# A change to a kernel

A Trainium2 kernel in raw Bass. Each change is traced through the code before it is run; then its result is given, and at the end why.

## The inputs

From the reference program:

~~~python
D_MODEL = 1024
BATCH = 1
SEQ = 512
DEPTH = 1
D_A = D_MODEL
K_A = 3
D_B = D_MODEL
K_B = 31
N_MEM = 256
N_HEADS = 4
HEAD_DIM = D_MODEL // N_HEADS
D_ATT = N_HEADS * HEAD_DIM
N_BRANCH = 3
D_FF = 2816
K_F = 3
EPS = 1e-6
IN_SPLITS = (3 * D_A, 3 * D_A + 2 * D_B, 3 * D_A + 2 * D_B + D_ATT)
D_IN = 3 * D_A + 2 * D_B + D_ATT + N_BRANCH * D_MODEL
N_MIXERS = 4
NEG = -1e30
BIG = 1e30
T5_BUCKETS = 32
T5_MAX_DIST = 128
ATTN_HEADS = 16
HEAD_DIM_2 = D_MODEL // ATTN_HEADS
KV_HEADS = 4
GQA = ATTN_HEADS // KV_HEADS
Q_BLOCK = 128
SWA_WINDOW = 128
RWKV_HEAD = 64
RWKV_HEADS = D_MODEL // RWKV_HEAD
RWKV_LORA_W = 64
RWKV_LORA_A = 64
RWKV_GN_EPS = 64e-5
NSA_CMP_LEN = 32
NSA_CMP_STRIDE = 16
NSA_CMP_HIDDEN = 128
NSA_SEL_LEN = 64
NSA_TOPK = 16
NSA_WINDOW = 512
NSA_SEL_QCHUNK = 64
LRU_WIDTH = 1280
LRU_BLOCKS = 16
LRU_BLOCK = LRU_WIDTH // LRU_BLOCKS
LRU_C = 8.0
CONV_WIDTH = 4
_drawn_inputs = setup_inputs
def setup_inputs(seed=0):
    out = dict(first_inputs(seed))
    for name, value in second_inputs(seed + 1).items():
        if name != "x":
            out[name + "_2"] = value
    return out
def setup_inputs(seed=0):
    import zlib
    import numpy as np
    out = dict(_drawn_inputs(seed))
    spreads = {}
    factors = {'norm_mix_g': 2.859,
     'norm_mem_g': 8.0,
     'b_gate': 8.0,
     'conv_b_bias': 4.177,
     'ln_b_g': 7.733,
     'ln_b_b': 8.0,
     'norm_ffn_g': 4.333,
     'norm_final_g': 2.913,
     'norm_g_2': 5.023,
     'a_sinks_2': 33.825}
    for name, (base, spread) in spreads.items():
        noise = np.random.default_rng([zlib.crc32(name.encode()), seed]).standard_normal(out[name].shape)
        drawn = base * np.exp(spread * noise) if base else spread * noise
        out[name] = __import__('jax').numpy.asarray(drawn.astype(out[name].dtype))
    for name, factor in factors.items():
        out[name] = (out[name] * factor).astype(out[name].dtype)
    return out
~~~

## The kernel

This version passes the check below. Parts that the changes do not touch are left out, as marked.

~~~python
from contextlib import ExitStack
import concourse.bass as bass
from concourse import mybir
F32 = mybir.dt.float32
F32R = mybir.dt.float32r
I32 = mybir.dt.int32
ALU = mybir.AluOpType
ACT = mybir.ActivationFunctionType
AX_X = mybir.AxisListType.X
P = 128
SEQ = 512
D = 1024
KT = D // P
MEM = 256
TAPS = 31
F_TILES = 22
HEADS_A, HEADS_B, KV_B = 4, 16, 4
# ... lines 18 to 20 left out
UNIT = KT * P
SLOTS = 4
# ... lines 23 to 33 left out
R_Z = 50
R_LAST = 52
ROUNDS = 54
# ... lines 37 to 43 stand in the diff
CONV_SHORT = (6, 0, 2, 6, 0, 3)
CONV_A = (6, 5)
CONV_ENDS = 3
LN_MEAN = 4
LN_CENTRE = {5: (0, 1), 6: (2, 3), 7: (4, 5), 8: (6, 7)}
LN_TOTAL = 9
LN_ROOT = 10
LN_TILES = {11: (0, 1), 12: (2, 3), 13: (4, 5), 14: (6, 7)}
# ... lines 52 to 65 stand in the diff
        def sb(name, shape, dt, kb=None):
            n = 4
            for v in shape[1:]:
                n *= v
            if kb is None:
                at = TEMPS + top[0]
                top[0] += (n + 31) // 32 * 32
            else:
                at = int(kb * 1024)
            return nc.alloc_sbuf_tensor_at(name, shape, dt, offset=base + at)
        TEMPS = 185 * 1024
        def sem(name):
            return ctx.enter_context(nc.semaphore(name))
        w_raw = sb("w_raw", [P, SLOTS, UNIT], F32, 0)
        raw = [w_raw[:, s, :] for s in range(SLOTS)]
        w_high = sb("w_high", [P, SLOTS, UNIT], F32R, 16)
        w_low = sb("w_low", [P, SLOTS, UNIT], F32R, 32)
# ... lines 83 to 85 left out
        x_in = sb("x_in", [P, KT, SEQ], F32, 97)
# ... lines 87 to 89 left out
        mem_high = sb("mem_high", [P, KT, MEM], F32R, 113)
        mem_low = sb("mem_low", [P, KT, MEM], F32R, 121)
        o_low = sb("o_low", [P, KT, SEQ], F32R, 113)
        ya_high = sb("ya_high", [P, KT, SEQ], F32R, 129)
        ya_low = sb("ya_low", [P, KT, SEQ], F32R, 145)
# ... lines 95 to 100 stand in the diff
        v_low = sb("v_low", [P, 2, D], F32R, 169)
        k_high = ya_low[:, :, 0:MEM]
        k_low = ya_low[:, :, MEM:2 * MEM]
        merged = sb("merged", [P, KT, SEQ], F32, 161)
# ... lines 105 to 111 stand in the diff
        xg_high = sb("xg_high", [P, KT, SEQ], F32R, 145)
        xg_low = sb("xg_low", [P, KT, SEQ], F32R, 161)
        rstd_ffn = sb("rstd_ffn", [P, SEQ], F32, 177)
        x2 = sb("x2", [P, KT, SEQ], F32, 48)
        bias = sb("bias", [P, HEADS_B, P], F32, 113)
# ... lines 117 to 128 left out
        probs = sb("probs", [P, 4, 2 * P], F32, 177)
# ... lines 130 to 133 left out
        par = sb("par", [P, N_PARAMS], F32)
# ... lines 135 to 140 left out
        convs = sb("convs", [P, 2, SEQ], F32)
        conv_acc, conv_sum = convs[:, 0, :], convs[:, 1, :]
        sw_probs_t.append(convs)
        part = sb("part", [P, 2, SEQ], F32)
        square_at = (TEMPS + top[0]) / 1024
        square = sb("square", [P, 2, SEQ], F32)
        sum_sq = sb("sum_sq", [P, SEQ], F32)
        stat_col = sb("stat_col", [P, 8], F32)
# ... lines 149 to 156 left out
        short_c = gate[:, 0, :]
        short_t = gate[:, 1, :]
        short_y = square[:, 0, :]
# ... lines 160 to 169 stand in the diff
        v_diff = sb("v_diff", [P, 3, 2 * P], F32, square_at + 2)
        ones, ident = ones_sb[:, :], ident_sb[:, :]
        def col(name, j):
            return par[:, bass.ds(j + PARAMS[name], 1)]
        acc = ctx.enter_context(nc.psum_tensor("acc", [P, SLOTS, SEQ], F32))
        side = ctx.enter_context(nc.psum_tensor("side", [P, 4, SEQ], F32))
# ... lines 176 to 182 stand in the diff
        weight_low = sem("weight_low")
        unit_done = sem("unit_done")
        taken = [sem(f"result_taken{s}") for s in range(SLOTS)]
        x_landed = [sem(f"x_landed{i}") for i in range(4)]
        x_again = sem("x_again")
# ... lines 188 to 196 stand in the diff
        zeros_set = sem("zeros_set")
        no_keys_set = sem("no_keys_set")
        squared = sem("squared")
        square_added = sem("square_added")
        sum_cleared = sem("sum_cleared")
        stat_done = sem("stat_done")
        stat_read = sem("stat_read")
        total_read = sem("total_read")
# ... lines 205 to 209 left out
        act_high = sem("act_high")
        act_low = sem("act_low")
# ... lines 212 to 248 left out
        tables_landed = sem("tables_landed")
        strip_done = sem("strip_done")
        strip_ready = sem("strip_ready")
        strip_stored = sem("strip_stored")
# ... lines 253 to 299 left out
        def uses(m, s):
            if not isinstance(m, int) or m < R_QKV:
                return m
# ... lines 303 to 308 stand in the diff
            if not isinstance(n, int) or n > 0:
                eng.wait_ge(s, n)
# ... lines 311 to 316 left out
        def take_window(act, it):
            p, n = it // 4, it % 4
            act.wait_ge(sw_pv, it + 1)
            act.activation(o2[:, 4 * p:4 * p + 4, n * P:(n + 1) * P],
                           acc[:, 2, :].rearrange("p (r c) -> p r c", r=4), ACT.Copy).then_inc(sw_out, 1)
# ... lines 322 to 348 stand in the diff
                sp.wait_ge(result_ready, t + 1)
                sp.dma_start(out[t * P:(t + 1) * P, SEQ:D], result[:, t, SEQ:D]).then_inc(stored, 16)
            sp.wait_ge(stored, 16 * 8)
# ... lines 352 to 371 stand in the diff
            toeplitz = bass.AP(rows_dram, P - 1, [[row - 1, P], [2 * P, HEADS_B], [1, P]])
            pool.wait_ge(unit_done, 4 * R_QKV)
# ... lines 374 to 376 left out
            pool.dma_start(g_last_rows[:, :], bass.AP(rows_g.tensor, 0, [[0, P], [1, D]])).then_inc(rows_landed, 16)
            pool.wait_ge(rows_landed, 16)
        @block.scalar
        def _(act):
# ... lines 381 to 389 stand in the diff
                n = KT * norm + k
                for w in waits:
                    act.wait_ge(*w)
                at_least(act, square_added, n - 1)
                act.activation(square[:, k % 2, 0:width], src, ACT.Square).then_inc(squared, 1)
            def root(norm, n=SEQ // P):
                cols, _ = stats(norm, n)
                act.wait_ge(recip_done, norm + 3)
                act.activation(root_col[:, cols], stat_col[:, cols], ACT.Sqrt).then_inc(root_done, 1)
            def high_tiles(first, high, width):
                for k in range(KT):
                    act.wait_ge(scaled, first - KT + k + 1)
                    act.activation(high[:, k, :], part[:, k % 2, 0:width], ACT.Copy).then_inc(act_high, 1)
            def gate_of(m, half, bias_col=None):
                act.wait_ge(unit_done, 4 * m + (2 * half + 1))
                at_least(act, taken[2 * half + 1], m)
                act.activation(gate[:, half, :], acc[:, 2 * half, :], ACT.Sigmoid,
                               bias=0.0 if bias_col is None else bias_col).then_inc(taken[2 * half], 1)
# ... lines 408 to 473 stand in the diff
            for s in range(SLOTS):
                act.wait_ge(taken[s], 2)
            with act.Fori(R_LONG, R_Q) as m:
                for s in range(SLOTS):
                    ahead(m, s)
                    if s % 2 == 1:
                        gate_of(m, s // 2)
                        j = 2 * m + (s // 2 - 2 * R_LONG)
                        act.activation(k_high[:, j, :], k_mem[:, j, :], ACT.Copy).then_inc(key_high, 1)
            act.wait_ge(key_low, KT)
            for b in range(2):
                act.activation(v_high[:, b, :], v_mem[:, b, :], ACT.Copy).then_inc(value_high, 1)
            with act.Fori(R_Q, R_SHORT) as m:
                for s in range(SLOTS):
                    ahead(m, s)
                    act.wait_ge(unit_done, 4 * m + (s + 1))
                    act.activation(q_high[:, 4 * m + (s - 4 * R_Q), :], acc[:, s, :], ACT.Copy,
# ... lines 491 to 496 stand in the diff
                        act.activation(probs[:, t, :], side[:, t // 2, MEM * (t % 2):MEM * (t % 2) + MEM], ACT.Exp,
                                       bias=small[:, 0, t:t + 1], accum_out=small[:, 1, t:t + 1])\
                           .then_inc(exp_done, 1)
                if stage == 4:
                    act.wait_ge(probs_turned, head + 1)
                    at_least(act, pv_done, head)
                    for b in range(2):
                        act.activation(probs_high[:, b, :], side[:, 2 + b, :], ACT.Copy).then_inc(turned_high, 1)
# ... lines 505 to 701 left out
        def _(pe):
# ... lines 703 to 719 left out
            def two(m, s, moving, ready, width=SEQ, between={}):
# ... lines 721 to 731 left out
                for i in range(2):
                    pe.wait_ge(weight_low, 4 * m + (s + i + 1))
                    for k in range(KT):
                        mm = pe.matmul(acc[:, s + i, 0:width], w_low[:, s + i, k * P:(k + 1) * P],
                                       moving[0][:, k, :], start=False, stop=k == KT - 1)
                    mm.then_inc(unit_done, 1)
            def rows(m, s, still, tiles, of=None):
# ... lines 739 to 742 left out
                for t in range(tiles) if of is None else of:
                    at = 2 * P * (t % half)
                    for k in range(KT):
                        for v, w in ((0, w_high), (0, w_low), (1, w_high)):
                            mm = pe.matmul(acc[:, s + t // half, at:at + 2 * P], still[v][:, k, t * P:(t + 1) * P],
                                           w[:, s:s + 2, k * P:(k + 1) * P], start=k == 0 and v == 0 and w is w_high,
                                           stop=k == KT - 1 and v == 1)
                if t == tiles - 1:
                    mm.then_inc(unit_done, 2)
# ... lines 752 to 765 stand in the diff
                cols, bank = stats(norm, width // P)
                for t in range(width // P):
                    mm = pe.transpose(side[:, bank, t * P:(t + 1) * P],
                                      root_col[:, cols][:, t:t + 1].broadcast_to((P, P)), ident)
# ... lines 770 to 781 stand in the diff
                pe.wait_ge(weight_high, i + 1)
                for w, v in ((w_high, 0), (w_high, 1), (w_low, 0)):
                    if w is w_low:
                        pe.wait_ge(weight_low, i + 1)
                    for k in range(KT):
                        mm = pe.matmul(acc[:, s, at:at + MEM], w[:, s, k * P:(k + 1) * P], memory[v][:, k, :],
                                       start=k == 0 and w is w_high and v == 0, stop=k == KT - 1 and w is w_low)
                mm.then_inc(unit_done, 1)
            def value_slab(g, i):
                m = R_KV + 2 + g
                pe.wait_ge(weight_high, 4 * m + i + 1)
                for o, w in ((mem_high, w_high), (mem_low, w_high), (mem_high, w_low)):
                    if w is w_low:
                        pe.wait_ge(weight_low, 4 * m + i + 1)
                    for c in range(2):
                        k = 2 * i + c
                        for t in range(2):
                            if g and k == 0 and o is mem_high and w is w_high:
                                pe.wait_ge(taken[2 + t], 2)
                            dst = acc[:, 2 + t, :] if g else side[:, t, :]
                            mm = pe.matmul(dst, o[:, k, t * P:(t + 1) * P], w[:, i, c * SEQ:(c + 1) * SEQ],
                                           start=k == 0 and o is mem_high and w is w_high,
# ... lines 804 to 827 stand in the diff
            for i in range(1, SLOTS):
                value_slab(0, i)
            for i in range(SLOTS):
                value_slab(1, i)
            two(R_LONG, 0, h, (act_low, KT))
# ... lines 833 to 837 left out
            def attend(head, stage):
                if stage == 0:
# ... lines 840 to 843 left out
                    for t in range(4):
                        for d in range(2):
                            for query, key in ((q_high, k_high), (q_high, k_low), (q_low, k_high)):
                                mm = pe.matmul(side[:, t // 2, MEM * (t % 2):MEM * (t % 2) + MEM],
# ... lines 848 to 913 left out
            def down_body(i):
                for e in range(12):
                    m, s = 3 * i + (R_DOWN + e // 4), e % 4
                    blocks = (range(0, 8), range(8, 15), range(15, 22))[e % 3]
                    if e < 3:
                        pe.wait_ge(ffn_low, blocks[-1] + 1)
# ... lines 920 to 928 stand in the diff
            total(N_FINAL, SEQ)
            pe.wait_ge(gained_added, KT)
            for t in range(SEQ // P):
                mm = pe.transpose(side[:, 2, t * P:(t + 1) * P], sum_gained[:, t * P:(t + 1) * P], ident)
            mm.then_inc(gained_stat, 1)
            product(R_QKV, 2, xn)
            pe.wait_ge(root2_done, 1)
            for t in range(SEQ // P):
                mm = pe.transpose(side[:, 2, t * P:(t + 1) * P], root_col[:, 4 + t:5 + t].broadcast_to((P, P)), ident)
            mm.then_inc(rstd2_ready, 1)
            product(R_QKV, 3, xn)
            pe.wait_ge(root_done, N_FINAL + 3)
            for t in range(SEQ // P):
                mm = pe.transpose(side[:, 3, t * P:(t + 1) * P], root_col[:, t:t + 1].broadcast_to((P, P)), ident)
# ... lines 943 to 1014 left out
            def last(k, t, half):
                s, bank = k % 4, last_bank(t, half)
                for o, w in ((o2_high, w_high), (o2_high, w_low), (o2_low, w_high)):
                    mm = pe.matmul(bank, o[:, k, t * P:(t + 1) * P], w[:, s, half * SEQ:(half + 1) * SEQ],
                                   start=False, stop=k == KT - 1 and o is o2_low)
                return mm
            for k in range(LAST_BY_TILE):
                pe.wait_ge(weight_low, 4 * R_LAST + k + 1)
                pe.wait_ge(gated_low, k + 1)
                for t in (2, 3, 0, 1):
# ... lines 1025 to 1031 left out
                    for half in range(2):
                        mm = last(k, t, half)
                mm.then_inc(unit_done, 1)
            pe.wait_ge(weight_low, 4 * R_LAST + KT)
            pe.wait_ge(gated_low, KT)
            for t in range(4):
                for half in range(2):
                    for k in range(LAST_BY_TILE, KT):
                        mm = last(k, t, half)
                    mm.then_inc(last_done, 1)
        @block.vector
        def _(dve):
            def take_low(m, s):
# ... lines 1045 to 1051 stand in the diff
            def clear_sum(n):
                dve.memset(sum_sq[:, :], 0.0).then_inc(sum_cleared, 1)
            def add_square(norm, k, slot, width=SEQ):
                n = k + KT * norm
                dve.wait_ge(squared, n + 1)
                at_least(dve, square_added, n)
                dve.wait_ge(sum_cleared, norm + 1)
                dve.tensor_tensor(sum_sq[:, 0:width], sum_sq[:, 0:width], square[:, slot, 0:width], ALU.add)\
                   .then_inc(square_added, 1)
            def add_rows(cols, bank, n):
                return dve.tensor_reduce(stat_col[:, cols], side[:, bank, 0:n * P].rearrange("p (t k) -> p t k", t=n),
                                         AX_X, ALU.add)
# ... lines 1064 to 1072 stand in the diff
                dve.reciprocal(stat_col[:, cols], stat_col[:, cols]).then_inc(recip_done, 1)
                if norm >= N_LN:
                    clear_sum(norm + 1)
            def scale_tile(first, k, src, gain, width):
                dve.scalar_tensor_tensor(part[:, k % 2, 0:width], src, col(gain, k), side[:, 3, 0:width],
                                         ALU.mult, ALU.mult).then_inc(scaled, 1)
            def low_tile(first, k, high, low, width):
                dve.wait_ge(act_high, first + k + 1)
                dve.tensor_tensor(low[:, k, :], part[:, k % 2, 0:width], high[:, k, :].bitcast(F32), ALU.subtract)\
                   .then_inc(act_low, 1)
            def scale_all(norm, first, src, gain, high, low, width):
                dve.wait_ge(rstd_ready, norm + 3)
# ... lines 1085 to 1091 left out
            def conv(tile, ops):
                for n in ops:
# ... lines 1094 to 1099 left out
                    w = col("long_w", TAPS * tile + (TAPS - 1 - shift))
                    if n == 0:
                        dve.wait_ge(taken[1 + 2 * (tile % 2)], R_LONG + tile // 2 + 1)
                        at_least(dve, conv_step, 32 * tile)
                        dve.tensor_scalar(conv_acc, long_u[:, tile, 0:SEQ], w, col("long_b", tile),
                                          ALU.mult, ALU.add).then_inc(conv_step, 1)
                    elif shift:
                        dve.wait_ge(conv_step, 32 * tile + n)
                        dve.scalar_tensor_tensor(conv_acc[:, shift:SEQ], long_u[:, tile, 1:SEQ + 1 - shift], w,
                                                 conv_acc[:, shift:SEQ], ALU.mult, ALU.add).then_inc(conv_step, 1)
                    else:
# ... lines 1111 to 1132 stand in the diff
            def add_mem_squares(c):
                dve.wait_ge(mem_squared, c + 1)
                at_least(dve, mem_added, c - 1)
                dve.tensor_tensor(sum_sq[:, :], sum_sq[:, :] if c > 1 else mem_sq[:, 0, :], mem_sq[:, c, :], ALU.add)\
                   .then_inc(mem_added, 1)
            def take_k(*tiles):
                for k in tiles:
                    dve.wait_ge(unit_done, 4 + k % 4 + 1)
                    dve.tensor_tensor(k_mem[:, k, :], acc[:, k % 4, MEM * (k // 4):MEM * (k // 4 + 1)], rstd_mem,
                                      ALU.mult).then_inc(taken[k % 4], 1)
            def x_tiles(*tiles):
# ... lines 1144 to 1192 stand in the diff
            def conv_by(n, at=[0]):
                for _ in range(n):
                    conv(at[0] // steps, [at[0] % steps])
                    at[0] += 1
# ... lines 1197 to 1411 left out
            def down_body(i):
                for e in range(12):
                    m, s, n = 3 * i + (R_DOWN + e // 4), e % 4, 4 * i + e // 3
                    ahead(m, s)
                    if e % 3 == 2:
# ... lines 1417 to 1424 left out
                        dve.wait_ge(act_high, 3 * KT + n + 1)
                        dve.scalar_tensor_tensor(xn_low[:, n, :], x2[:, n, :], gain2[:, n:n + 1],
                                                 xn_high[:, n, :].bitcast(F32), ALU.mult, ALU.subtract)\
                           .then_inc(act_low, 1)
            dve.wait_ge(ffn_mul, F_TILES)
            dve.memset(sum_gained, 0.0).then_inc(gained_cleared, 1)
            dve.wait_ge(gained_cleared, 1)
            g_final = par[:, PARAMS["g_final"]:PARAMS["g_final"] + KT]
# ... lines 1433 to 1440 stand in the diff
                dst, scale = (q2[:, k, :], 1.0 / 8) if k < KT else (k2[:, k - KT, :], 1.0)
                dve.scalar_tensor_tensor(dst, acc[:, k % 4, :], scale, rstd2, ALU.mult, ALU.mult)\
# ... lines 1443 to 1453 stand in the diff
            dve.wait_ge(gained_read, 1)
            dve.scalar_tensor_tensor(stat_col[:, 4:8], stat_col[:, 0:4], EPS * D, stat_col[:, 4:8],
                                     ALU.mult, ALU.add).then_inc(second_step, 1)
            dve.wait_ge(second_step, 1)
            dve.reciprocal(stat_col[:, 4:8], stat_col[:, 4:8]).then_inc(second_step, 1)
            dve.reciprocal(stat_col[:, 0:4], stat_col[:, 0:4]).then_inc(recip_done, 1)
# ... lines 1460 to 1588 left out
def distance_columns():
    import numpy as np
    exact, buckets, far = 16, 32, 128
    picks = np.zeros((buckets, 2 * P), np.float32)
    for i in range(2 * P):
        dist = (P - 1 - i) % WINDOW
        large = exact + int(np.float32(np.log(max(dist, 1) / exact)) / np.log(far / exact) * (buckets - exact)) \
            if dist >= exact else 0
        picks[dist if dist < exact else min(large, buckets - 1), i] = 1.0
    return picks
def kernel(**inputs):
# ... lines 1600 to 1624 left out
    weights = np.concatenate([
# ... lines 1626 to 1629 left out
        units(qkv), units(w_z), w_last.reshape(KT, P, D),
    ])
    def channels(t):
        return np.ascontiguousarray(t.reshape(-1, KT, P).transpose(2, 1, 0))
    def cols(t):
# ... lines 1635 to 1641 stand in the diff
        np.broadcast_to(a["a_sinks_2"][0].reshape(2, 2, 2, 2).transpose(0, 2, 1, 3).reshape(-1), (P, HEADS_B)),
    ], 1)
# ... lines 1644 to 1655 stand in the diff
    args = [nc.dram_tensor(n, v.shape, mybir.dt.from_np(v.dtype), kind="ExternalInput").ap()
            for n, v in arrays.items()]
    out = nc.dram_tensor("out", (SEQ, D), F32, kind="ExternalOutput").ap()
    build(nc, *args, out)
# ... lines 1660 to 1662 left out
~~~

## The check

Each version is built for the chip and then run in the instruction-level simulator with its race detector on. The run must end, and the outputs must be finite and agree with the reference within bounds. A version can fail by a data race, a semaphore race, a deadlock, NaN or inf, wrong values, a read of memory that it has not written, or a refusal by the build. The simulator fills memory that was never written with NaN and refuses most reads of bytes that still belong to an earlier tile.

## Change 1, to the kernel above

~~~diff
--- before.py
+++ after.py
@@ -37,7 +37,8 @@
 DOWN_SKIPS = 4
 LAST_BY_TILE = 5
 CHUNKS = 4
-EARLY = 3
+EARLY = SLOTS
+SPARE = 2
 CHUNK = UNIT // CHUNKS
 CONV_LONG = (5, 4)
 CONV_Q = 4
@@ -52,14 +53,14 @@
 Z_BANK = 3
 PARAMS = {}
 _at = 0
-for _name, _n in (("g_mem", KT), ("g_mix", KT), ("long_w", KT * TAPS), ("long_b", KT), ("ln_g", KT), ("ln_b", KT),
+for _name, _n in (("g_mix", KT), ("long_w", KT * TAPS), ("long_b", KT), ("ln_g", KT), ("ln_b", KT),
                   ("gate_b", 3 * KT), ("short_w", 3 * KT), ("g_ffn", KT), ("ffn_w", 3 * 2 * F_TILES),
                   ("g_final", KT), ("g_second", KT), ("g_last", KT), ("sinks", HEADS_B)):
     PARAMS[_name] = _at
     _at += _n
 N_PARAMS = _at
 N_MEM, N_X, N_LN, N_FFN, N_FINAL, N_LAST = range(-2, 4)
-def build(nc, weights, x, mem, params, consts, table, onehot, rows_g, out):
+def build(nc, weights, x, x_tokens, mem, params, consts, tables, rows_g, out):
     with ExitStack() as ctx:
         base = 16512
         top = [0]
@@ -95,6 +96,7 @@
         yb_high = sb("yb_high", [P, KT, SEQ], F32R, 129)
         yb_low = sb("yb_low", [P, KT, SEQ], F32R, 145)
         mem_in = sb("mem_in", [P, KT, MEM], F32, 161)
+        mem_first = sb("mem_first", [P, KT + MEM], F32, 159)
         k_mem = sb("k_mem", [P, KT, MEM], F32, 161)
         v_mem = sb("v_mem", [P, 2, D], F32, 169)
         v_high = sb("v_high", [P, 2, D], F32R, 161)
@@ -105,7 +107,8 @@
         m_high = sb("m_high", [P, KT, SEQ], F32R, 97)
         m_low = sb("m_low", [P, KT, SEQ], F32R, 113)
         mem_sq = sb("mem_sq", [P, CHUNKS, 2 * MEM], F32, 48)
-        x_sq = sb("x_sq", [P, KT, SEQ], F32, 64)
+        w_spare = sb("w_spare", [P, SPARE, UNIT], F32, 56)
+        x_rows = sb("x_rows", [P, SEQ // P, D], F32, 64)
         x1 = sb("x1", [P, KT, SEQ], F32, 80)
         f_high = sb("f_high", [P, F_TILES, SEQ], F32R, 97)
         f_low = sb("f_low", [P, F_TILES, SEQ], F32R, 141)
@@ -160,10 +163,8 @@
         mean = conv_sum
         sum_gained = conv_sum
         ffn_y = [gate[:, 0, :], gate[:, 1, :], conv_acc, conv_sum]
-        strip = part[0:HEADS_B, 0, 0:2 * P]
-        onehot_sb = convs[0:32, 0, 0:2 * P]
-        table_sb = convs[0:32, 0, 2 * P:2 * P + HEADS_B]
-        x_sum = part[:, 0, :]
+        strip = probs[0:HEADS_B, 0, :]
+        tables_sb = convs[0:32, 0, 0:2 * P + HEADS_B]
         rstd_mem = gate[:, 0, 0:MEM]
         rstd2 = square[:, 0, :]
         probs_low = sb("probs_low", [P, 2, SEQ], F32R, square_at + 2)
@@ -176,7 +177,12 @@
         strip_dram = nc.dram_tensor("strip_dram", [HEADS_B, 2 * P], F32, kind="Internal")
         rows_dram = nc.dram_tensor("rows_dram", [P, HEADS_B * 2 * P], F32, kind="Internal")
         landed = [sem(f"weights_landed{s}") for s in range(SLOTS)]
+        alone_landed = [sem(f"alone_landed{s}") for s in range(EARLY)]
         first_landed = [sem(f"first_landed{c}") for c in range(CHUNKS)]
+        first_high = sem("first_high")
+        mem_first_landed = sem("mem_first_landed")
+        x_rows_landed = [sem(f"x_rows_landed{i}") for i in range(2)]
+        x_summed = sem("x_summed")
         chunk_high = sem("chunk_high")
         chunk_low = sem("chunk_low")
         weight_high = sem("weight_high")
@@ -188,9 +194,6 @@
         mem_landed = [sem(f"mem_landed{i}") for i in range(CHUNKS)]
         mem_squared = sem("mem_squared")
         mem_added = sem("mem_added")
-        x_squared = sem("x_squared")
-        x_added = sem("x_added")
-        gain_landed = sem("gain_landed")
         par_landed = sem("par_landed")
         consts_landed = sem("consts_landed")
         pads_set = sem("pads_set")
@@ -303,6 +306,12 @@
             if m < R_LAST:
                 return m - DOWN_SKIPS
             return R_Z - DOWN_SKIPS + m - R_LAST + (KT if s == Z_BANK else 0)
+        def raw_of(m, s):
+            return w_spare[:, s, :] if isinstance(m, int) and m == 1 and s < SPARE else raw[s][:, :]
+        def mem_tile(k):
+            return mem_in[:, k, :] if k else mem_first[:, KT:KT + MEM]
+        def folds(norm):
+            return norm + (3 if norm == N_MEM else 2)
         def stats(norm, n):
             return (slice(4, 4 + n), 2) if norm == N_MEM else (slice(0, n), 3)
         def at_least(eng, s, n):
@@ -322,27 +331,43 @@
         block = ctx.enter_context(nc.Block())
         @block.sync
         def _(sp):
-            for c in range(CHUNKS):
+            for s in range(EARLY):
+                sp.dma_start(w_raw[:, s, 0:CHUNK], weights[s, :, 0:CHUNK]).then_inc(alone_landed[s], 16)
+            for c in range(1, CHUNKS):
                 at = c * CHUNK
                 sp.dma_start(w_raw[:, 0:EARLY, at:at + CHUNK],
                              weights[0:EARLY, :, at:at + CHUNK].rearrange("u p c -> p u c"))\
                   .then_inc(first_landed[c], 16)
-            for s in range(EARLY, SLOTS):
-                sp.dma_start(raw[s][:, :], weights[s]).then_inc(landed[s], 16)
-            def load(m, s):
-                sp.wait_ge(weight_low, 4 * m + (s - 3))
+                if c < CHUNKS - 1:
+                    tiles = slice(2 * c + 2, 2 * c + 4)
+                    sp.dma_start(mem_in[:, tiles, :],
+                                 mem[:, KT:KT + KT * MEM].rearrange("p (k n) -> p k n", k=KT)[:, tiles, :])\
+                      .then_inc(mem_landed[c + 1], 16)
+            for s in range(SPARE):
+                sp.dma_start(w_spare[:, s, :], weights[SLOTS + s]).then_inc(landed[s], 16)
+            def load(m, s, units=None):
+                sp.wait_ge(weight_low, 4 * m + (s - 3) if units is None else units)
                 sp.dma_start(raw[s][:, :], weights[4 * m + s]).then_inc(landed[s], 16)
             def load_x(i):
                 sp.dma_start(x_in[:, 2 * i:2 * i + 2, :], x[:, 2 * i:2 * i + 2, :]).then_inc(x_landed[i], 16)
+            def load_rows(i):
+                sp.dma_start(x_rows[:, 2 * i:2 * i + 2, :],
+                             x_tokens.rearrange("(t p) d -> p t d", p=P)[:, 2 * i:2 * i + 2, :])\
+                  .then_inc(x_rows_landed[i], 16)
+            load(1, 2)
+            load(1, 3)
+            load(2, 0, 1)
+            load_rows(0)
+            load_rows(1)
+            load(2, 1, 2)
+            sp.dma_start(par[:, :], params).then_inc(par_landed, 16)
             load_x(0)
             load_x(1)
-            load(1, 0)
-            load(1, 1)
+            load(2, 2)
             load_x(2)
-            load(1, 2)
             load_x(3)
-            load(1, 3)
-            with sp.Fori(2, ROUNDS) as m:
+            load(2, 3)
+            with sp.Fori(3, ROUNDS) as m:
                 for s in range(SLOTS):
                     load(m, s)
             for t in range(4):
@@ -352,20 +377,19 @@
         @block.gpsimd
         def _(pool):
             pool.memset(conv_sum, 0.0).then_inc(zeros_set, 1)
+            pool.dma_start(tables_sb, tables).then_inc(tables_landed, 16)
             pool.dma_start(ones, consts[:, 0:P]).then_inc(consts_landed, 16)
             pool.dma_start(ident, consts[:, P:2 * P]).then_inc(consts_landed, 16)
             pool.memset(long_u[:, :, 0:1], 0.0).then_inc(pads_set, 1)
             pool.memset(no_keys[:, :], NEG).then_inc(no_keys_set, 1)
+            pool.wait_ge(strip_ready, 1)
+            pool.dma_start(strip_dram[:, :], strip).then_inc(strip_stored, 16)
+            pool.wait_ge(strip_stored, 16)
             pool.wait_ge(ln_low, KT)
             pool.dma_start(x1[:, :, :], x).then_inc(x_again, 16)
             pool.wait_ge(ffn_low, F_TILES)
-            pool.dma_start(table_sb, table).then_inc(tables_landed, 16)
-            pool.dma_start(onehot_sb, onehot).then_inc(tables_landed, 16)
             pool.dma_start(own_keys[:, :], consts[:, 2 * P:3 * P]).then_inc(masks_landed, 16)
             pool.dma_start(older_keys[:, :], consts[:, 3 * P:4 * P]).then_inc(masks_landed, 16)
-            pool.wait_ge(strip_ready, 1)
-            pool.dma_start(strip_dram[:, :], strip).then_inc(strip_stored, 16)
-            pool.wait_ge(strip_stored, 16)
             row = HEADS_B * 2 * P
             pool.dma_start(rows_dram[:, :], bass.AP(strip_dram, 0, [[0, P], [1, row]])).then_inc(strip_stored, 16)
             pool.wait_ge(strip_stored, 32)
@@ -381,9 +405,9 @@
             def round_high(m, s):
                 if isinstance(m, int) and m >= ROUNDS:
                     return
-                act.wait_ge(landed[s], 16 * m + (16 if s >= EARLY else 0))
+                act.wait_ge(landed[s], 16 * m)
                 at_least(act, unit_done, 4 * m + (s - 3))
-                act.activation(w_high[:, s, :], raw[s][:, :], ACT.Copy).then_inc(weight_high, 1)
+                act.activation(w_high[:, s, :], raw_of(m, s), ACT.Copy).then_inc(weight_high, 1)
             def ahead(m, s):
                 round_high(m + (s + 2) // 4, (s + 2) % 4)
             def squares(norm, k, src, width, *waits):
@@ -408,66 +432,68 @@
             def x_high(k):
                 act.wait_ge(scaled, k + 1)
                 act.activation(h_high[:, k, :], part[:, k % 2, :], ACT.Copy).then_inc(act_high, 1)
-            def load_memory(c):
-                act.dma_start(mem_in[:, 2 * c:2 * c + 2, :], mem[:, 2 * c:2 * c + 2, :]).then_inc(mem_landed[c], 16)
-            load_memory(0)
-            act.dma_start(par[:, 0:KT], params[:, 0:KT]).then_inc(gain_landed, 16)
-            for c in range(1, CHUNKS):
-                load_memory(c)
-            act.dma_start(par[:, KT:N_PARAMS], params[:, KT:N_PARAMS]).then_inc(par_landed, 16)
+            act.dma_start(mem_first[:, :], mem[:, 0:KT + MEM]).then_inc(mem_first_landed, 16)
+            act.dma_start(mem_in[:, 1, :], mem[:, KT + MEM:KT + 2 * MEM]).then_inc(mem_landed[0], 16)
+            act.dma_start(mem_in[:, 2:4, :], mem[:, KT + 2 * MEM:KT + 4 * MEM].rearrange("p (k n) -> p k n", k=2))\
+               .then_inc(mem_landed[1], 16)
             for c in range(CHUNKS):
-                act.wait_ge(first_landed[c], 16)
                 for s in range(EARLY):
                     at = c * CHUNK
-                    act.activation(w_high[:, s, at:at + CHUNK], raw[s][:, at:at + CHUNK], ACT.Copy)\
-                       .then_inc(chunk_high if c < CHUNKS - 1 else weight_high, 1)
-                if c == 0:
-                    act.wait_ge(gain_landed, 16)
-                act.wait_ge(mem_landed[c], 16)
-                for k in range(2 * c, 2 * c + 2):
-                    act.activation(mem_high[:, k, :], mem_in[:, k, :], ACT.Copy, scale=col("g_mem", k))\
-                       .then_inc(act_high, 1)
+                    if c or s:
+                        act.wait_ge(first_landed[c] if c else alone_landed[s], 16)
+                        act.activation(w_high[:, s, at:at + CHUNK], raw[s][:, at:at + CHUNK], ACT.Copy)\
+                           .then_inc(chunk_high if c < CHUNKS - 1 else weight_high, 1)
+                    if s == 0:
+                        for k in range(2 * c, 2 * c + 2):
+                            act.wait_ge(mem_landed[c] if k else mem_first_landed, 16)
+                            act.activation(mem_high[:, k, :], mem_tile(k), ACT.Copy, scale=mem_first[:, k:k + 1])\
+                               .then_inc(act_high, 1)
+            act.wait_ge(strip_done, 1)
+            act.activation(strip, side[0:HEADS_B, 2, 0:2 * P], ACT.Copy).then_inc(strip_ready, 1)
             def unit_high(*units):
                 for i in units:
                     round_high(i // 4, i % 4)
             def mem_squares(c):
+                if c == 0:
+                    act.activation(mem_sq[:, 0, 0:MEM], mem_tile(0), ACT.Square)
+                    act.activation(mem_sq[:, 0, MEM:2 * MEM], mem_tile(1), ACT.Square).then_inc(mem_squared, 1)
+                    return
                 act.activation(mem_sq[:, c, :].rearrange("p (a b) -> p a b", a=2), mem_in[:, 2 * c:2 * c + 2, :],
                                ACT.Square).then_inc(mem_squared, 1)
-            def x_squares(i):
-                act.wait_ge(x_landed[i], 16)
-                for k in (2 * i, 2 * i + 1):
-                    act.activation(x_sq[:, k, :], x_in[:, k, :], ACT.Square).then_inc(x_squared, 1)
+            def x_squares(*tiles):
+                for t in tiles:
+                    act.wait_ge(x_rows_landed[t // 2], 16)
+                    act.activation(x_rows[:, t, :], x_rows[:, t, :], ACT.Square, accum_out=stat_col[:, t:t + 1])\
+                       .then_inc(x_summed, 1)
             def take_values(g):
                 act.wait_ge(unit_done, 4 * (R_KV + 2 + g) + SLOTS)
                 for t in range(2):
                     src = acc[:, 2 + t, :] if g else side[:, t, :]
                     act.activation(v_mem[:, t, SEQ * g:SEQ * (g + 1)], src, ACT.Copy,
                                    scale=root_col[:, 4 + t:5 + t]).then_inc(taken[2 * g + t], 2)
-            unit_high(3)
             for c in range(CHUNKS):
                 mem_squares(c)
-            unit_high(4)
-            x_squares(0)
-            unit_high(5)
-            x_squares(1)
-            unit_high(6)
-            x_squares(2)
-            unit_high(7)
-            x_squares(3)
-            unit_high(8, 9)
+            unit_high(4, 5, 6, 7, 8)
             root(N_MEM, MEM // P)
+            x_squares(0, 1)
+            unit_high(9)
+            x_squares(2, 3)
+            root(N_X)
             unit_high(10, 11)
-            root(N_X)
             for k in range(2):
                 x_high(k)
-            unit_high(12, 13)
-            for k in range(2, 5):
-                x_high(k)
-            unit_high(14, 15)
+            unit_high(12)
+            x_high(2)
+            unit_high(13)
+            x_high(3)
+            unit_high(14)
+            x_high(4)
             take_values(0)
-            for k in range(5, 7):
-                x_high(k)
-            unit_high(16, 17)
+            unit_high(15)
+            x_high(5)
+            unit_high(16)
+            x_high(6)
+            unit_high(17)
             x_high(7)
             take_values(1)
             act.wait_ge(par_landed, 16)
@@ -491,6 +517,7 @@
                                    scale=1.0 / 16).then_inc(query_high, 1)
             def attend(head, stage):
                 if stage == 1:
+                    act.wait_ge(strip_stored, 16)
                     act.wait_ge(scores_done, head + 1)
                     act.wait_ge(row_max, head + 1)
                     for t in range(4):
@@ -752,14 +779,12 @@
             def total(norm, width):
                 if norm == N_MEM:
                     pe.wait_ge(mem_added, CHUNKS)
-                elif norm == N_X:
-                    pe.wait_ge(x_added, KT - 1)
+                    pe.wait_ge(strip_ready, 1)
                 else:
                     pe.wait_ge(square_added, KT * (norm + 1))
                 bank = stats(norm, 1)[1]
-                sums = x_sum if norm == N_X else sum_sq
                 for t in range(width // P):
-                    mm = pe.transpose(side[:, bank, t * P:(t + 1) * P], sums[:, t * P:(t + 1) * P], ident)
+                    mm = pe.transpose(side[:, bank, t * P:(t + 1) * P], sum_sq[:, t * P:(t + 1) * P], ident)
                 mm.then_inc(stat_done, 1)
             def spread(norm, width):
                 pe.wait_ge(root_done, norm + 3)
@@ -770,12 +795,25 @@
                 mm.then_inc(rstd_ready, 1)
             h = (h_high, h_low)
             memory = (mem_high, mem_low)
-            def key_part(i, k):
+            def key_part(c, i, by_tile):
                 s, at = i % 4, MEM * (i // 4)
-                for w, v in ((w_high, 0), (w_high, 1), (w_low, 0)):
+                passes = [(k, o) for k in range(2 * c, 2 * c + 2) for o in range(3)] if by_tile else \
+                    [(k, o) for o in range(3) for k in range(2 * c, 2 * c + 2)]
+                for k, o in passes:
+                    if o == 0:
+                        if c == 0 and i == 0:
+                            pe.wait_ge(first_high, 1)
+                        else:
+                            at_least(pe, *((chunk_high, EARLY * c + i) if c < CHUNKS - 1 else (weight_high, i + 1)))
+                        pe.wait_ge(act_high, k + 1)
+                    if o == 1:
+                        pe.wait_ge(act_low, k + 1)
+                    if o == 2:
+                        at_least(pe, *((chunk_low, EARLY * c + i + 1) if c < CHUNKS - 1 else (weight_low, i + 1)))
+                    w, v = ((w_high, 0), (w_high, 1), (w_low, 0))[o]
                     mm = pe.matmul(acc[:, s, at:at + MEM], w[:, s, k * P:(k + 1) * P], memory[v][:, k, :],
-                                   start=k == 0 and w is w_high and v == 0, stop=k == KT - 1 and w is w_low)
-                if k == KT - 1:
+                                   start=k == 0 and o == 0, stop=k == KT - 1 and o == 2)
+                if c == CHUNKS - 1:
                     mm.then_inc(unit_done, 1)
             def key_unit(i):
                 s, at = i % 4, MEM * (i // 4)
@@ -804,24 +842,20 @@
                                            stop=k == KT - 1 and w is w_low)
                 mm.then_inc(unit_done, 1)
             pe.wait_ge(zeros_set, 1)
-            for width in (SEQ, SEQ, SEQ, MEM):
+            for width in (SEQ, SEQ):
                 pe.matmul(side[:, 3, 0:width], conv_sum[:, 0:P], conv_sum[:, 0:width], start=True, stop=True)
-            for k in range(KT):
-                c = k // 2
-                if k % 2 == 0 and c < CHUNKS - 1:
-                    pe.wait_ge(chunk_low, EARLY * (c + 1))
-                if k == 2 * CHUNKS - 2:
-                    pe.wait_ge(weight_low, EARLY)
-                pe.wait_ge(act_low, k + 1)
+            for c in range(CHUNKS):
                 for i in range(EARLY):
-                    key_part(i, k)
-            for i in range(EARLY, 6):
-                key_unit(i)
+                    key_part(c, i, c == 0 and i == 0)
+                if c == 0:
+                    pe.wait_ge(tables_landed, 16)
+                    pe.matmul(side[0:HEADS_B, 2, 0:2 * P], tables_sb[:, 2 * P:2 * P + HEADS_B], tables_sb[:, 0:2 * P],
+                              start=True, stop=True).then_inc(strip_done, 1)
+            key_unit(4)
             pe.wait_ge(consts_landed, 32)
             total(N_MEM, MEM)
-            key_unit(6)
-            key_unit(7)
-            total(N_X, SEQ)
+            for i in range(5, KT):
+                key_unit(i)
             spread(N_MEM, MEM)
             value_slab(0, 0)
             spread(N_X, SEQ)
@@ -920,9 +954,6 @@
                     product(m, s, (f_high, f_low), blocks=blocks, bank=e // 3, first=e % 3 == 0,
                             last=e % 3 == 2, used=i + R_DOWN)
             down_body(0)
-            pe.wait_ge(tables_landed, 32)
-            pe.matmul(side[0:HEADS_B, 2, 0:2 * P], table_sb, onehot_sb, start=True, stop=True)\
-              .then_inc(strip_done, 1)
             down_body(1)
             xn = (xn_high, xn_low)
             two(R_QKV, 0, xn, (act_low, 3 * KT))
@@ -1045,7 +1076,7 @@
                 if isinstance(m, int) and m >= ROUNDS:
                     return
                 dve.wait_ge(weight_high, 4 * m + (s + 1))
-                dve.tensor_tensor(w_low[:, s, :], raw[s][:, :], w_high[:, s, :].bitcast(F32), ALU.subtract)\
+                dve.tensor_tensor(w_low[:, s, :], raw_of(m, s), w_high[:, s, :].bitcast(F32), ALU.subtract)\
                    .then_inc(weight_low, 1)
             def ahead(m, s):
                 take_low(m + (s + 2) // 4, (s + 2) % 4)
@@ -1064,9 +1095,12 @@
             def mean_square(norm, width):
                 n = width // P
                 cols, bank = stats(norm, n)
-                dve.wait_ge(stat_done, norm + 3)
-                add_rows(cols, bank, n).then_inc(total_read, 1)
-                dve.wait_ge(total_read, norm + 3)
+                if norm == N_X:
+                    dve.wait_ge(x_summed, n)
+                else:
+                    dve.wait_ge(stat_done, folds(norm))
+                    add_rows(cols, bank, n).then_inc(total_read, 1)
+                    dve.wait_ge(total_read, folds(norm))
                 dve.tensor_scalar(stat_col[:, cols], stat_col[:, cols], 1.0 / D, EPS, ALU.mult, ALU.add)\
                    .then_inc(stat_read, 1)
                 dve.wait_ge(stat_read, norm + 3)
@@ -1111,22 +1145,25 @@
                         dve.wait_ge(conv_step, 32 * tile + n)
                         dve.scalar_tensor_tensor(long_u[:, tile, 1:SEQ + 1], long_u[:, tile, 1:SEQ + 1], w,
                                                  conv_acc, ALU.mult, ALU.add).then_inc(conv_step, 1)
+            dve.wait_ge(alone_landed[0], 16)
+            dve.tensor_copy(w_high[:, 0, 0:CHUNK], raw[0][:, 0:CHUNK]).then_inc(first_high, 1)
             for c in range(CHUNKS):
                 for s in range(EARLY):
                     at = c * CHUNK
-                    if c < CHUNKS - 1:
-                        dve.wait_ge(chunk_high, EARLY * c + s + 1)
+                    if c == 0 and s == 0:
+                        dve.wait_ge(first_high, 1)
+                    elif c < CHUNKS - 1:
+                        dve.wait_ge(chunk_high, EARLY * c + s)
                     else:
                         dve.wait_ge(weight_high, s + 1)
                     dve.tensor_tensor(w_low[:, s, at:at + CHUNK], raw[s][:, at:at + CHUNK],
                                       w_high[:, s, at:at + CHUNK].bitcast(F32), ALU.subtract)\
                        .then_inc(chunk_low if c < CHUNKS - 1 else weight_low, 1)
-                dve.wait_ge(gain_landed, 16)
-                for k in range(2 * c, 2 * c + 2):
-                    dve.wait_ge(act_high, k + 1)
-                    dve.scalar_tensor_tensor(mem_low[:, k, :], mem_in[:, k, :], col("g_mem", k),
-                                             mem_high[:, k, :].bitcast(F32), ALU.mult, ALU.subtract)\
-                       .then_inc(act_low, 1)
+                    for k in range(2 * c, 2 * c + 2) if s == 0 else ():
+                        dve.wait_ge(act_high, k + 1)
+                        dve.scalar_tensor_tensor(mem_low[:, k, :], mem_tile(k), mem_first[:, k:k + 1],
+                                                 mem_high[:, k, :].bitcast(F32), ALU.mult, ALU.subtract)\
+                           .then_inc(act_low, 1)
             def unit_low(*units):
                 for i in units:
                     take_low(i // 4, i % 4)
@@ -1144,49 +1181,42 @@
                 for k in tiles:
                     if k > 1:
                         dve.wait_ge(act_low, KT + k - 1)
+                    dve.wait_ge(x_landed[k // 2], 16)
                     scale_tile(KT, k, x_in[:, k, :], "g_mix", SEQ)
                     if k:
                         low_tile(KT, k - 1, h_high, h_low, SEQ)
-            def add_x_squares(*tiles):
-                for k in tiles:
-                    dve.wait_ge(x_squared, k + 1)
-                    at_least(dve, x_added, k - 1)
-                    dve.tensor_tensor(x_sum, x_sum if k > 1 else x_sq[:, 0, :], x_sq[:, k, :], ALU.add)\
-                       .then_inc(x_added, 1)
-            unit_low(3)
-            add_mem_squares(1)
-            add_mem_squares(2)
-            unit_low(4)
-            add_mem_squares(3)
+            for c in range(1, CHUNKS):
+                add_mem_squares(c)
             dve.wait_ge(mem_added, CHUNKS - 1)
             dve.tensor_tensor(sum_sq[:, 0:MEM], sum_sq[:, 0:MEM], sum_sq[:, MEM:2 * MEM], ALU.add)\
                .then_inc(mem_added, 1)
-            unit_low(5)
-            add_x_squares(1, 2)
-            unit_low(6)
-            add_x_squares(3, 4)
-            unit_low(7)
+            unit_low(4, 5, 6)
             mean_square(N_MEM, MEM)
-            add_x_squares(5, 6, 7)
-            unit_low(8, 9)
+            unit_low(7, 8, 9)
             mean_square(N_X, SEQ)
+            unit_low(10)
             dve.wait_ge(par_landed, 16)
             dve.wait_ge(rstd_ready, 1)
             dve.tensor_copy(rstd_mem, side[:, 2, 0:MEM]).then_inc(rstd_mem_kept, 1)
             dve.wait_ge(rstd_mem_kept, 1)
-            take_k(0, 4, 1, 5)
-            unit_low(10, 11)
+            take_k(2, 6)
+            unit_low(11)
+            take_k(3, 7)
             dve.wait_ge(rstd_ready, 2)
-            x_tiles(0, 1)
-            take_k(2, 6, 3, 7)
-            x_tiles(2)
-            unit_low(12, 13)
-            x_tiles(3, 4, 5)
-            unit_low(14, 15)
-            x_tiles(6)
-            unit_low(16, 17)
-            x_tiles(7)
+            x_tiles(0, 1, 2)
+            unit_low(12)
+            x_tiles(3)
+            unit_low(13)
+            take_k(0, 4)
+            x_tiles(4)
+            unit_low(14)
+            x_tiles(5)
+            take_k(1, 5)
+            unit_low(15)
+            x_tiles(6, 7)
+            unit_low(16)
             low_tile(KT, KT - 1, h_high, h_low, SEQ)
+            unit_low(17)
             dve.wait_ge(pads_set, 1)
             dve.wait_ge(zeros_set, 1)
             steps = TAPS + 1
@@ -1433,8 +1463,6 @@
             g_second = par[:, PARAMS["g_second"]:PARAMS["g_second"] + KT]
             dve.tensor_tensor(gain2[:, :], g_final, g_second, ALU.mult).then_inc(gain2_done, 1)
             down_body(0)
-            dve.wait_ge(strip_done, 1)
-            dve.tensor_copy(strip, side[0:HEADS_B, 2, 0:2 * P]).then_inc(strip_ready, 1)
             down_body(1)
             def root_times(k):
                 dve.wait_ge(unit_done, 4 * R_QKV + k + 1)
@@ -1443,11 +1471,11 @@
                    .then_inc(taken[k % 4], 1)
             for s in range(2):
                 ahead(R_QKV, s)
-            dve.wait_ge(stat_done, N_FINAL + 3)
+            dve.wait_ge(stat_done, folds(N_FINAL))
             add_rows(slice(0, 4), 3, 4).then_inc(total_read, 1)
             dve.wait_ge(gained_stat, 1)
             add_rows(slice(4, 8), 2, 4).then_inc(gained_read, 1)
-            dve.wait_ge(total_read, N_FINAL + 3)
+            dve.wait_ge(total_read, folds(N_FINAL))
             dve.tensor_scalar(stat_col[:, 0:4], stat_col[:, 0:4], 1.0 / D, EPS, ALU.mult, ALU.add)\
                .then_inc(stat_read, 1)
             dve.wait_ge(stat_read, N_FINAL + 3)
@@ -1635,7 +1663,7 @@
         t = np.atleast_2d(t)
         return t.reshape(t.shape[0], -1, P).transpose(2, 1, 0).reshape(P, -1)
     params = np.concatenate([
-        cols(a["norm_mem_g"][0]), cols(a["norm_mix_g"][0]), cols(a["conv_b_w"][0]), cols(a["conv_b_bias"][0]),
+        cols(a["norm_mix_g"][0]), cols(a["conv_b_w"][0]), cols(a["conv_b_bias"][0]),
         cols(a["ln_b_g"][0]), cols(a["ln_b_b"][0]), cols(a["b_gate"][0]), cols(a["conv_a_w"][0]),
         cols(a["norm_ffn_g"][0]), cols(a["conv_ffn_w"][0]), cols(a["norm_final_g"]), cols(a["norm_g_2"][0]),
         cols(a["final_g_2"]),
@@ -1644,12 +1672,12 @@
     arrays = {
         "weights": np.ascontiguousarray(weights),
         "x": channels(a["x"][0]),
-        "mem": channels(a["mem"][0]),
+        "x_tokens": np.ascontiguousarray(a["x"][0]),
+        "mem": np.concatenate([cols(a["norm_mem_g"][0]), channels(a["mem"][0]).reshape(P, -1)], 1),
         "params": np.ascontiguousarray(params),
         "consts": np.concatenate([np.ones((P, P), np.float32), np.eye(P, dtype=np.float32),
                                   np.triu(np.ones((P, P), np.float32)), np.triu(np.ones((P, P), np.float32), 1)], 1),
-        "table": np.ascontiguousarray(a["t5_table_2"]),
-        "onehot": distance_columns(),
+        "tables": np.concatenate([distance_columns(), a["t5_table_2"]], 1),
         "rows_g": np.ascontiguousarray(a["final_g_2"]).reshape(1, D),
     }
     nc = bacc.Bacc("TRN2", target_bir_lowering=False, num_devices=1)
~~~

### Trace

1. Inventory, in diff order.
- EARLY becomes 4 and SPARE 2. `g_mem` leaves PARAMS. Arguments `x_tokens` and `tables` arrive.
- New SBUF: `mem_first` at 159K, `w_spare` at 56K, `x_rows` at 64K (was `x_sq`). `strip` moves into `probs`; the tables become one view, `convs[0:32, 0, 0:272]`.
- New semaphores: `alone_landed`, `first_high`, `mem_first_landed`, `x_rows_landed`, `x_summed`. Gone: `x_squared`, `x_added`, `gain_landed`.
- Helpers `raw_of`, `mem_tile`, `folds`.
- SP: new load order, units 4 and 5 into `w_spare`, `load(2, 0, 1)`, `load(2, 1, 2)`.
- Pool: tables and strip move to the start.
- ACT: chunk loop, strip copy, x row sums through `accum_out`, new order; attention stage 1 waits `strip_stored`.
- PE: `key_part` by chunk, strip matmul in side bank 2, no `total(N_X)`.
- DVE: first chunk copy, `folds`, reordered units and takes.
- Host: params, memory, tables and x_tokens layouts.

2. Space. `mem_sq` is 4*512*4 = 8 KiB, 48K to 56K. `w_spare` is 2*1024*4 = 8 KiB, 56K to 64K. `x_rows` is 16 KiB, 64K to 80K. `mem_first` is 264*4 = 1056 bytes from 159K, inside `ya_low`, below `mem_in` at 161K. `k_high`, on `ya_low`, is first written in the R_LONG loop, after the memory tiles are consumed. The placements of `h_high` and `h_low` are left out. x tiles are scaled only after `mean_square(N_X)` has waited for `x_summed` 4 and after `unit_low(4, 5, 6)`, so tiles laid over `x_rows` or `w_spare` come after their readers.

3. Chunk counters. ACT skips c=0, s=0, so `chunk_high` is 3 after c=0, 7 after c=1, 11 after c=2. DVE and PE wait `EARLY * c + s`: 1 at (0,1), 4 at (1,0), 11 at (2,3). Each names the right increment. `chunk_low` gets 4 per chunk; PE waits `EARLY * c + i + 1`. The (0,0) piece comes from DVE under `first_high`, awaited by both DVE and PE. The last chunk uses `weight_high` and `weight_low` 1 to 4. These agree.

4. Memory tiles. Tile 0 and the gains come by `mem_first_landed`, tile 1 by `mem_landed[0]`, 2:4 by [1], 4:6 (c=1) by [2], 6:8 (c=2) by [3]. ACT waits `mem_landed[c]`. DVE follows `act_high`. No tile lacks a writer; `mem_in[:, 0]` is no longer read. The first half of `mem_sq[:, 0]` has no increment, but the second half follows it on ScalarE, which the Trainium skill page on PSUM calls strict FIFO.

5. Statistics. `x_rows[p, t, :]` is token 128t+p and its squared sum lands in `stat_col[:, t]`, the layout the transposed fold gave. `stat_done` is now 1 for N_MEM and 2 for N_LN; `folds(-2)` = 1, `folds(0)` = 2, `folds(2)` = 4. `stat_read` and `recip_done` still step for N_X. Other waits on `stat_done` may stand in left-out lines; nothing is guessed.

6. Strip. PE waits `tables_landed` 16, writes side bank 2, ACT copies it, and `total(N_MEM)` waits `strip_ready` before writing that bank. Stationary is 32x16, moving 32x256, both legal. Pool stores the strip; ACT waits `strip_stored` 16 before `probs` is overwritten. The second increment follows Pool's own wait for 16. Closed.

7. Progress. `root(N_MEM)` needs `mean_square(N_MEM)`, which needs units 4 to 6, rounded by ACT before. `unit_high(9)` needs `unit_done` 6, from key unit 5. `mean_square(N_X)` needs unit 9 and four row sums, both ahead of `root(N_X)`. Unit 12 needs `unit_done` 9, then `x_tiles(3)` needs `x_high(2)`. Units 13, 14 and 15 need 10, 11 and 12, from value slabs on units already low. Slab (1,0) needs `taken[2]` and `taken[3]` at 2, given by `take_k(2, 6)` and `take_k(3, 7)`. Unit 17 needs 14. The last low tile waits `x_high(7)`, after unit 17 high, needing nothing later from DVE. No cycle shows.

8. Raw slot reuse. `load(1, 2)` waits `weight_low` 3, `load(1, 3)` waits 4, `load(2, 0, 1)` waits 1 and writes raw[0], whose readers ended with unit 0's last low chunk. `load(2, 2)` waits 7, `load(2, 3)` waits 8, `load(3, 0)` waits 9. The bytes are safe.

9. Is each `landed` count also safe? SP issues `sp.dma_start(w_spare[:, s, :], weights[SLOTS + s]).then_inc(landed[s], 16)`. Unit 8 then goes through `load(2, 0, 1)`, adding 16 to the same `landed[0]`. ACT's `round_high(1, 0)` waits `act.wait_ge(landed[s], 16 * m)`, that is 16, and reads `w_spare[:, 0, :]`.
Before the change `load(m, s)` waited for the slot's previous unit to be made low, which implied its landing had been observed. Here the effective gate before `load(2, 0, 1)` is `weight_low` 4, from `load(1, 3)`. That covers units 0 to 3, from `alone_landed` and `first_landed`; unit 4's low would be value 5. No SP wait implies that the spare DMA landed.
So both DMAs may be in flight on `landed[0]`, and engines finishing unit 8 early can help fill the 16 while part of unit 4 is missing.

10. Does the common SP queue order them? The Trainium skill page on DMA states that completion is not FIFO per issuing engine, and that two DMAs in flight on one semaphore can satisfy an earlier count too soon. Transfers take time and the spare has a head start, so simulated values may well be right; a happens-before check does not get an order from that. Slot 1 repeats it: unit 5 and `load(2, 1, 2)` share `landed[1]`, gated by no more than 4. Slots 2 and 3 are clean, since 7 and 8 imply units 6 and 7 were consumed.

11. Remaining `taken` orders. The ACT waits for `taken[s]` 2 come after `x_high(7)`, which waits `scaled` 8, after every `take_k` in DVE order. No new ambiguity.

12. Weighing. Space, chunk counts, statistics, strip and progress hold on the printed lines. The one fault is the wait for 16 on `landed[0]` and `landed[1]`, which increments of two unordered DMAs can meet. It exists in the dependence graph on every run, though bad timing is unlikely. The forecast is a semaphore race; the remaining doubt is whether the detector treats DMAs of one queue as ordered.

Verdict before the run: it fails with a semaphore race (chance of passing: 36 in 100).

### Result

The version failed with a semaphore race.

~~~text
SemaphoreRace: SP (I-143) increments semaphore 100:weights_landed0 from 16 to 32 and is not ordered after Activation (I-294)'s wait for it >= 16, which can be met by SP (I-136) (incremented it to 16) and also by this update: on hardware the wait may pass after either.
~~~

## Trying a fix

Step 9 found this fault and step 10 its repeat: SP's I-136 is the spare load on `weights_landed0`, I-143 is `load(2, 0, 1)`, and Activation's I-294 is the wait for 16. SP must observe each spare landing before reloading slots 0 and 1. Moving `take_k(0, 4)` and `take_k(1, 5)` similarly leaves `taken[0]` and `taken[1]` ambiguous at 2; waiting for 4 counts both contributors.

~~~diff
--- before.py
+++ after.py
@@ -348,4 +348,6 @@
             def load(m, s, units=None):
                 sp.wait_ge(weight_low, 4 * m + (s - 3) if units is None else units)
+                if units is not None:
+                    sp.wait_ge(landed[s], 16 * (m - 1))
                 sp.dma_start(raw[s][:, :], weights[4 * m + s]).then_inc(landed[s], 16)
             def load_x(i):
@@ -499,5 +501,5 @@
             act.wait_ge(par_landed, 16)
             for s in range(SLOTS):
-                act.wait_ge(taken[s], 2)
+                act.wait_ge(taken[s], 4)
             with act.Fori(R_LONG, R_Q) as m:
                 for s in range(SLOTS):
~~~

The added SP waits put the increments to 32 after the 16 from each spare load, so a wait for 16 has one meaning. The spare loads are issued earlier and wait on nothing, so no cycle arises. Each `taken` semaphore gets two counts from `take_k` and two from `take_values` before the changed wait. No space or semaphore is added. A fold count or an overlap in left-out lines remains the main risk. Chance of passing: 77 in 100.

The patched version passed the check.

The run shows that the patched version passes the check; it was not run on a chip. The first hunk cures the fault, slot 1 included, and keeps unit 8's load from overlapping unit 4's, and unit 9's from overlapping unit 5's. "SP must observe each spare landing" is too strong: a separate semaphore for the spare loads, or SP waits for `weight_low` 5 and 6, would also do. "ambiguous at 2" is false: `x_high(7)` waits `scaled` 8, after `take_k(1, 5)`, so all four counts precede the wait. That hunk is unneeded and untested alone.

## Why change 1 failed

A wait for a count tolerates an uncounted increment ordered after it or after the counted increments. Before the change, a slot's reload waited until its previous unit was made low, which gave that order.

On a chip the values could come out wrong: the Trainium skill's DMA page says two in-flight DMAs sharing a semaphore can meet the earlier count before the earlier data has landed.

The trace in hindsight. The forecast was right. Step 9 decided it: it computed the wait of 16, found `weight_low` 4 as the strongest gate before unit 8, and set it against the 5 that unit 4 needs. Recounted, these hold. The result settles the doubt in step 12: the detector does not treat these two DMAs of one queue as ordered in completion. Step 10's slot 1 case follows from the same code (gate 4 against the 6 that unit 5 needs), but the message names only slot 0, and no run tested slot 1 alone. Step 11 also holds. Step 2 leaves the places of `h_high` and `h_low` open, and step 5 leaves unseen `stat_done` waits open; the patched version passed with both unchanged. Step 12's "bad timing is unlikely" is a guess.

To carry over. When two DMAs increment one semaphore and an engine waits for the first one's count alone, check that the second DMA is ordered after that wait or after that count was reached, or give it another semaphore. A free destination buffer does not prove this order.
